# A change to a kernel

A Trainium2 kernel in raw Bass. Each change is traced through the code before it is run; then its result is given, and at the end why.

## The inputs

From the reference program:

~~~python
D_MODEL = 1024
BATCH = 1
SEQ = 1024
DEPTH = 2
DEC_BATCH = 8
DEC_SEQ = 1
PAST_LEN = 256
PAGE_SIZE = 128
MLSTM_HEADS = 4
MLSTM_DV = D_MODEL // 2 // MLSTM_HEADS
MLSTM_DK = MLSTM_DV // 2
MLSTM_CHUNK = 128
FOX_HEADS = 8
FOX_DH = D_MODEL // 2 // FOX_HEADS
Q_BLOCK = 128
RWKV_DH = 64
RWKV_HEADS = D_MODEL // RWKV_DH
RWKV_DECAY_RANK = 64
RWKV_A_RANK = 64
RWKV_G_RANK = 128
FFN_HIDDEN = -(-8 * D_MODEL // (3 * 256)) * 256
EPS = 1e-6
GN_EPS = 64e-5
IN_SIZES = (MLSTM_HEADS * MLSTM_DK, MLSTM_HEADS * MLSTM_DK, MLSTM_HEADS * MLSTM_DV, MLSTM_HEADS * MLSTM_DV,
            MLSTM_HEADS, MLSTM_HEADS, FOX_HEADS * FOX_DH, FOX_HEADS * FOX_DH, FOX_HEADS * FOX_DH, FOX_HEADS)
IN_COLS = sum(IN_SIZES)
MIX_WIDTH = MLSTM_HEADS * MLSTM_DV + FOX_HEADS * FOX_DH
kernel_name = 'mlstm_fox_rwkv7_hybrid_step'
~~~

The reference program's inputs, by name, type and shape:

~~~text
x_prompt: float32 [1, 1024, 1024]
x_sample: float32 [8, 1, 1024]
cache_fox_k: float32 [1, 20, 128, 8, 64]
cache_fox_v: float32 [1, 20, 128, 8, 64]
cache_fox_lf: float32 [1, 20, 128, 8]
state_mlstm_c: float32 [1, 8, 4, 64, 128]
state_mlstm_n: float32 [1, 8, 4, 64]
state_mlstm_m: float32 [1, 8, 4]
state_rwkv_s: float32 [1, 8, 16, 64, 64]
state_rwkv_shift: float32 [1, 8, 1024]
page_table: int32 [8, 2]
norm_g: float32 [2, 4, 1024]
hyb_w_in: float32 [1, 1024, 3088]
mlstm_i_bias: float32 [1, 4]
mlstm_f_bias: float32 [1, 4]
mlstm_out_g: float32 [1, 512]
fox_f_bias: float32 [1, 8]
hyb_w_out: float32 [1, 1024, 1024]
rwkv_mix: float32 [1, 6, 1024]
rwkv_w_r: float32 [1, 1024, 1024]
rwkv_w_k: float32 [1, 1024, 1024]
rwkv_w_v: float32 [1, 1024, 1024]
rwkv_w_o: float32 [1, 1024, 1024]
rwkv_w0: float32 [1, 1024]
rwkv_w1: float32 [1, 1024, 64]
rwkv_w2: float32 [1, 64, 1024]
rwkv_a0: float32 [1, 1024]
rwkv_a1: float32 [1, 1024, 64]
rwkv_a2: float32 [1, 64, 1024]
rwkv_g1: float32 [1, 1024, 128]
rwkv_g2: float32 [1, 128, 1024]
rwkv_k_k: float32 [1, 1024]
rwkv_k_a: float32 [1, 1024]
rwkv_r_k: float32 [1, 16, 64]
rwkv_ln_w: float32 [1, 1024]
rwkv_ln_b: float32 [1, 1024]
ffn_w_gate: float32 [2, 1024, 2816]
ffn_w_up: float32 [2, 1024, 2816]
ffn_w_down: float32 [2, 2816, 1024]
~~~

## The kernel

This version passes the check below. Parts that the changes do not touch are left out, as marked.

~~~python
import math
from contextlib import ExitStack
import numpy as np
import concourse.bass as bass
from concourse import mybir
F32 = mybir.dt.float32
F32R = mybir.dt.float32r
I32 = mybir.dt.int32
ALU = mybir.AluOpType
ACT = mybir.ActivationFunctionType
AX = mybir.AxisListType
P = 128
D = 1024
TP = 1024
NS = 8
T = TP + NS
KT = D // P
NCH = 3
CH = T // NCH
NT = TP // P
EPS = 1e-6
GN_EPS = 64e-5
HID = 2816
HT = HID // P
HG = 4
HGROUPS = HT // HG
HREST = HT - HG * HGROUPS
MH, DK, DV = 4, 64, 128
FH, DH = 8, 64
# ... lines 30 to 32 left out
START = 1
LN2 = math.log(2.0)
class Steps:
    def __init__(self, sem, names):
        self.sem, self.names = sem, list(names)
# ... lines 38 to 41 left out
    def chain(self, eng, ins, name, n=None):
        ins.then_inc(self.sem, 1)
        eng.wait_ge(self.sem, (self[name] if n is None else self.of(name, n)) + START)
class Order:
    def __init__(self, sem, names, ahead, first, end, items):
        self.sem, self.value, self.done = sem, {}, 0
# ... lines 48 to 57 left out
def decoder_step(nc, io):
    with ExitStack() as ctx:
# ... lines 60 to 68 left out
        def sem(name):
            sems.append(ctx.enter_context(nc.semaphore(name)))
            return sems[-1]
        def start(eng, part):
            for s in sems[part::5]:
                eng.sem_inc(s, START)
        def dram(name, shape):
            return nc.dram_tensor(name, shape, F32, kind="Internal").ap()
        ident = sb("ident", [P, P])
        ones = sb("ones", [P, P])
        base_xT = take(KT * T * 4)
        xT = nc.alloc_sbuf_tensor_at("xT", [P, KT, T], F32, offset=base_xT)
# ... lines 81 to 84 left out
        w_hi, w_lo = (nc.alloc_sbuf_tensor_at(n, [P, 2, KT, P], F32R, offset=slots[n]) for n in ("w_hi", "w_lo"))
# ... lines 86 to 106 left out
        gains = vecs[:, 0:64].rearrange("p (n k) -> p n k", k=KT)
        def vec(name, k):
            return vecs[:, VEC[name] + k:VEC[name] + k + 1]
        ROW = T * 4
        act_hi = at("hl", "act_hi", [P, KT, T], 0, F32R)
        act_lo = at("hl", "act_lo", [P, KT, T], KT * ROW, F32R)
        oT = at("o", "oT", [P, KT, T], 0)
        hid_hi = at("h", "hid_hi", [P, HG, T], 0, F32R)
        hid_lo = at("h", "hid_lo", [P, HG, T], HG * ROW, F32R)
        sq = at("s", "sq", [P, 2, T], 0)
        hf = at("s", "hf", [P, 2, T], 0)
        acc = at("s", "acc", [P, T], 2 * ROW)
        sg = at("s", "sg", [P, T], 2 * ROW)
        rstd = at("s", "rstd", [P, T], 3 * ROW)
        lnv = at("s", "lnv", [P, T], 4 * ROW)
        stage = at("s", "stage", [P, 2, T], 3 * ROW)
        PS = ctx.enter_context(nc.psum_tensor("PS", [P, 8, 512], F32))
# ... lines 124 to 131 left out
        w_split = [sem("w_split0"), sem("w_split1")]
        psum_full = [sem("psum_full0"), sem("psum_full1")]
        psum_free = [sem("psum_free0"), sem("psum_free1")]
        act_ready = sem("act_ready")
        hf_ready, hi_ready = sem("hf_ready"), sem("hi_ready")
        sq_ready, sq_used, ss_ready, ln_ready, rstd_ready = (
            sem(s) for s in ("sq_ready", "sq_used", "ss_ready", "ln_ready", "rstd_ready"))
        x_ready = sem("x_ready")
# ... lines 140 to 142 left out
        hid_hi_ready, hid_ready = sem("hid_hi_ready"), sem("hid_ready")
# ... lines 144 to 147 left out
        plan = {}
# ... lines 149 to 166 left out
        def setup_gpsimd(pool):
            pool.memset(w_raw[:, :, :, :], 0.0).then_inc(setup_done, 1)
            pool.memset(ident[:, :], 0.0).then_inc(setup_done, 1)
            pool.memset(ones[:, :], 1.0).then_inc(setup_done, 1)
# ... lines 171 to 198 left out
        def load_x_tensor(pe):
            pe.wait_ge(setup_done, 8 + START)
            for t in range(NT):
                pe.wait_ge(x_loaded[t * XP // NT], 16 + START)
                for half in range(2):
                    if t >= 2:
                        pe.wait_ge(xt_free[half], t - 1 + START)
# ... lines 206 to 208 left out
                    mm.then_inc(xt_full[half], 1)
# ... lines 210 to 219 left out
            nc.tensor.transpose(PS[:, 5, P:172], vec_in[0:44, 1, :], ident[0:44, 0:44]).then_inc(vec_full, 1)
        def spread_tensor(pe, b):
            n = NT // 2
            pe.wait_ge(x_squared, (n if b == 0 else NT + 1) + START)
            for t in range(n):
                mm = nc.tensor.matmul(PS[:, 6 + b, P * t:P * t + P], ss_col[:, n * b + t:n * b + t + 1].broadcast_to([P, P]), ident[:, :],
                                      start=True, stop=True)
            if b:
                mm = nc.tensor.matmul(PS[:, 4, 0:NS], ss_col[0:NS, NT:NT + 1].broadcast_to([NS, P]), ident[0:NS, 0:NS],
                                      start=True, stop=True)
            mm.then_inc(ss_spread[b], 1)
        def x_copy(eng_copy, half, t):
            src = PS[:, 2 * (t % 2) + half, :].rearrange("p (k n) -> p k n", k=4)
            return eng_copy(xT[:, 4 * half:4 * half + 4, P * t:P * t + P], src)
        def load_x_scalar(act):
# ... lines 235 to 241 left out
            for t in range(NT):
# ... lines 243 to 249 left out
                x_copy(nc.scalar.copy, 0, t).then_inc(xt_free[0], 1)
# ... lines 251 to 253 left out
            half_rstd(0, slice(0, TP // 2), PS[:, 6, :])
            act.wait_ge(xt_full[0], NT + 1 + START)
            nc.scalar.copy(xT[:, :, TP:T], PS[:, 0, 0:KT * NS].rearrange("p (k n) -> p k n", k=KT)).then_inc(xt_free[0], 1)
            half_rstd(1, slice(TP // 2, TP), PS[:, 7, :])
            half_rstd(1, slice(TP, T), PS[:, 4, 0:NS])
            act.wait_ge(x_ln, 3 + START)
            nc.scalar.activation(rstd[:, :], lnv[:, :], ACT.Exp, scale=-0.5).then_inc(rstd_ready, 1)
# ... lines 261 to 263 left out
                x_copy(nc.vector.tensor_copy, 1, t).then_inc(xt_free[1], 1)
            dve.wait_ge(vec_full, 1 + START)
            nc.vector.tensor_copy(vecs[:, :], PS[:, 5, 0:172]).then_inc(gain_in, 1)
            dve.wait_ge(xt_free[0], NT + 1 + START)
            dve.wait_ge(xt_free[1], NT + START)
        SUMMED_ON_TENSOR = (2, 4, 6)
# ... lines 270 to 279 stand in the diff
            g = KT * (n - 1) + k
            if g >= 2:
                act.wait_ge(sq_used, g - 1 + START)
            return nc.scalar.activation(squares(n, k) if len(src.shape) == 2 else chunks(squares(n, k)), src, ACT.Square).then_inc(sq_ready, 1)
        def rstd_scalar(act, n):
            nc.scalar.preload_act_table_set("natural_log_exp_and_others")
            sum_ready(act, n)
            nc.scalar.activation(chunks(lnv[:, :]), PS[:, 5:8, 0:CH] if n in DEFERRED else banks(0), ACT.Ln, bias=EPS_C, scale=1.0 / D).then_inc(ln_ready, 1)
            act.wait_ge(ln_ready, n + START)
            nc.scalar.activation(rstd[:, :], lnv[:, :], ACT.Exp, scale=-0.5).then_inc(rstd_ready, 1)
# ... lines 290 to 294 left out
        def sum_vector(dve, n, k):
            g = KT * (n - 1) + k
            dve.wait_ge(sq_ready, g + 1 + START)
            if k == 0:
                nc.vector.tensor_copy(acc[:, :], sq[:, k % 2, :]).then_inc(sq_used, 1)
            else:
# ... lines 301 to 307 stand in the diff
                pe.wait_ge(ln_ready, n - 1 + START)
                for k in range(KT):
                    pe.wait_ge(sq_ready, KT * (n - 1) + k + 1 + START)
                    for c in range(NCH):
# ... lines 312 to 321 stand in the diff
            for k in range(KT + 1):
                if k < KT:
                    if k >= 2:
                        dve.wait_ge(act_ready, KT * r + k - 1 + START)
                    make(k).then_inc(hf_ready, 1)
                if k >= 1:
                    dve.wait_ge(hf_ready, KT * made(r) + k + START)
                    dve.wait_ge(hi_ready, KT * r + k + START)
                    nc.vector.tensor_tensor(act_lo[:, k - 1, :], hf[:, (k - 1) % 2, :],
                                            act_hi[:, k - 1, :].bitcast(F32), ALU.subtract).then_inc(act_ready, 1)
        def split_scalar(act, r):
            for k in range(KT):
                act.wait_ge(hf_ready, KT * made(r) + k + 1 + START)
                nc.scalar.copy(act_hi[:, k, :], hf[:, k % 2, :]).then_inc(hi_ready, 1)
        def normed(dve, n):
            dve.wait_ge(rstd_ready, n + 1 + START)
            dve.wait_ge(gain_in, 1 + START)
            return lambda k: nc.vector.scalar_tensor_tensor(hf[:, k % 2, :], xT[:, k, :], gains[:, n, k:k + 1],
                                                            rstd[:, :], ALU.mult, ALU.mult)
        add_t = sem("add_t")
        def add_normed_vector(dve, n, m):
            dve.wait_ge(rstd_ready, n + 1 + START)
            if n == 5:
                dve.wait_ge(x_back, 16 + START)
            for k in range(KT + 1):
                if k < KT:
                    if k >= 2:
                        dve.wait_ge(x_ready, KT * m + k - 1 + START)
                    nc.vector.scalar_tensor_tensor(hf[:, k % 2, :], oT[:, k, :], gains[:, n, k:k + 1], rstd[:, :],
                                                   ALU.mult, ALU.mult).then_inc(add_t, 1)
                if k >= 1:
                    dve.wait_ge(add_t, KT * m + k + START)
                    nc.vector.tensor_tensor(xT[:, k - 1, :], xT[:, k - 1, :], hf[:, (k - 1) % 2, :],
                                            ALU.add).then_inc(x_ready, 1)
        def add_split_vector(dve, n, m, r):
            dve.wait_ge(rstd_ready, n + 1 + START)
            if n == 5:
                dve.wait_ge(x_back, 16 + START)
            for k in range(KT + 2):
                if k < KT:
                    if k >= 2:
                        dve.wait_ge(x_ready, KT * m + k - 1 + START)
                    nc.vector.scalar_tensor_tensor(hf[:, k % 2, :], oT[:, k, :], gains[:, n, k:k + 1], rstd[:, :],
                                                   ALU.mult, ALU.mult).then_inc(add_t, 1)
                if 1 <= k <= KT:
                    dve.wait_ge(add_t, KT * m + k + START)
                    nc.vector.tensor_tensor(xT[:, k - 1, :], xT[:, k - 1, :], hf[:, (k - 1) % 2, :],
                                            ALU.add).then_inc(x_ready, 1)
# ... lines 370 to 373 left out
        def gain_split_scalar(act, n, m):
            for k in range(KT):
                act.wait_ge(x_ready, KT * m + k + 1 + START)
                nc.scalar.activation(act_hi[:, k, :], xT[:, k, :], ACT.Identity, scale=gains[:, n, k:k + 1]).then_inc(hi_ready, 1)
                square_scalar(act, n, k, xT[:, k, :])
            rstd_scalar(act, n)
        def load_w(sp, u, k, src, dst=None):
            sp.wait_ge(w_split[u], k + START)
            sp.dma_start(w_raw[:, u, 0:src.shape[1], :] if dst is None else dst, src).then_inc(w_loaded[u], 16)
        def split_w(pool, u, k, kts, hi_count):
            pool.wait_ge(w_loaded[u], 16 * (k + 1) + START)
            pool.wait_ge(psum_full[u], k + START)
            pool.sem_inc(w_turn, 1)
            nc.gpsimd.tensor_copy(w_hi[:, u, 0:kts, :], w_raw[:, u, 0:kts, :]).then_inc(w_hi_done, 1)
            pool.wait_ge(w_hi_done, hi_count + START)
            nc.gpsimd.tensor_tensor(w_lo[:, u, 0:kts, :], w_raw[:, u, 0:kts, :],
                                    w_hi[:, u, 0:kts, :].bitcast(F32), ALU.subtract).then_inc(w_split[u], 1)
# ... lines 391 to 395 left out
        def tile_products(pe, u, k, hi, lo, kts, ready, ready_base):
            pe.wait_ge(w_split[u], k + 1 + START)
            pe.wait_ge(psum_free[u], k + START)
            for kt in range(kts):
                pe.wait_ge(ready, ready_base + kt + 1 + START)
# ... lines 401 to 404 left out
            mm.then_inc(psum_full[u], 1)
# ... lines 406 to 410 left out
        def load_pairs(sp, name, pairs, w, c0=0, k_off=0):
# ... lines 412 to 415 left out
        def store_scalar(act, name, pairs, dst, row0, s0, func=ACT.Copy, k_off=0):
            k0, k1 = plan[name][0] + k_off, plan[name][1] + k_off
            with act.Fori(0, pairs) as i:
                for u, k in ((0, k0), (1, k1)):
                    act.wait_ge(psum_full[u], k + i + 1 + START)
                    act.wait_ge(stored[u], (i + s0) * 16 + START)
                    nc.scalar.activation(chunks(stage[:, u, :]), banks(u), func).then_inc(psum_free[u], 1)
                    act.wait_ge(psum_free[u], k + i + 1 + START)
                    act.dma_start(dst[bass.ds(i * (2 * P) + (row0 + P * u), P), :], stage[:, u, :]).then_inc(stored[u], 16)
        def keep_scalar(act, name, n, r):
            act.wait_ge(act_ready, KT * (r + 1) + START)
            for j in range(KT):
                u = j % 2
                k = plan[name][u] + j // 2
                act.wait_ge(psum_full[u], k + 1 + START)
                square_scalar(act, n, j, banks(u))
                nc.scalar.copy(chunks(oT[:, j, :]), banks(u)).then_inc(psum_free[u], 1)
# ... lines 433 to 436 left out
        def ffn_groups(eng, body):
            with eng.Fori(0, HGROUPS) as g:
                body(g, HG)
            body(HGROUPS, HREST)
        def ffn_sync(sp, l):
            name = f"ffn{l}"
            k0, k1 = plan[name]
            wg, wu, wd = ffn_weights(l)
            def body(g, n):
                with sp.Fori(0, n) as i:
                    load_w(sp, 0, g * 8 + (i + k0), wg[:, :, bass.ds(g * (HG * P) + i * P, P)])
                    load_w(sp, 1, g * 8 + (i + k1), wu[:, :, bass.ds(g * (HG * P) + i * P, P)])
                with sp.Fori(0, KT // 2) as i:
                    for u, k in ((0, k0), (1, k1)):
                        load_w(sp, u, g * 8 + (i + (k + n)), wd[:, bass.ds(g * HG, n), bass.ds(i * (2 * P) + P * u, P)])
            ffn_groups(sp, body)
        def ffn_gpsimd(pool, l):
            k0, k1 = plan[f"ffn{l}"]
            def body(g, n):
                for count, kts, off in ((n, KT, 0), (KT // 2, n, n)):
                    with pool.Fori(0, count) as i:
# ... lines 458 to 460 left out
        def ffn_tensor(pe, l, r, norm):
            k0, k1 = plan[f"ffn{l}"]
            def first_gate():
                pe.wait_ge(ln_ready, norm - 1 + START)
                pe.wait_ge(w_split[0], k0 + 1 + START)
                pe.wait_ge(psum_free[0], k0 + START)
                pe.wait_ge(psum_free[1], k1 + START)
                for kt in range(KT):
                    pe.wait_ge(sq_ready, KT * (norm - 1) + kt + 1 + START)
                    for c in range(NCH):
                        mm = nc.tensor.matmul(PS[:, 5 + c, 0:CH], ones[:, :], squares(norm, kt)[:, CH * c:CH * c + CH], start=(kt == 0), stop=(kt == KT - 1))
                    mm.then_inc(sq_used, 1)
                    pe.wait_ge(act_ready, KT * r + kt + 1 + START)
                    for c in range(NCH):
                        for part, (w, x) in enumerate(((w_hi, act_hi), (w_hi, act_lo), (w_lo, act_hi))):
                            mm = nc.tensor.matmul(PS[:, c, 0:CH], w[:, 0, kt, :], x[:, kt, CH * c:CH * c + CH],
                                                  start=(kt == 0 and part == 0), stop=(kt == KT - 1 and part == 2))
                mm.then_inc(psum_full[0], 1)
                pe.wait_ge(ln_ready, norm + START)
                tile_products(pe, 1, k1, act_hi, act_lo, KT, act_ready, KT * r)
            def body(g, n, done=0):
# ... lines 482 to 490 stand in the diff
                body(g, HG)
            body(HGROUPS, HREST)
        def ffn_scalar(act, l, n):
            k0, k1 = plan[f"ffn{l}"]
            h0 = l * HT
            def body(g, count):
                with act.Fori(0, count) as i:
                    act.wait_ge(psum_free[0], g * 8 + (i + (k0 + 1)) + START)
                    act.wait_ge(hid_ready, g * HG + (i + h0) + START)
                    nc.scalar.activation(sg[:, :], hf[:, 1, :], ACT.Silu).then_inc(sg_ready, 1)
                    act.wait_ge(psum_free[1], g * 8 + (i + (k1 + 1)) + START)
                    nc.scalar.copy(hid_hi[:, bass.ds(i, 1), :], hf[:, 0:1, :]).then_inc(hid_hi_ready, 1)
            ffn_groups(act, body)
            act.wait_ge(hid_ready, (l + 1) * HT + START)
            for j in range(KT):
                act.wait_ge(psum_free[j % 2], HGROUPS * 8 + (k0, k1)[j % 2] + HREST + j // 2 + 1 + START)
                square_scalar(act, n, j, oT[:, j, :])
            rstd_scalar(act, n)
        def ffn_vector(dve, l, m, norm):
            k0, k1 = plan[f"ffn{l}"]
            h0 = l * HT
            dve.wait_ge(act_ready, KT * (m + 1) + START)
            nc.vector.memset(oT[:, :, :], 0.0).then_inc(o_zero, 1)
            dve.wait_ge(o_zero, l + 1 + START)
            dve.wait_ge(rstd_ready, norm + START)
            def body(g, n):
                with dve.Fori(0, n) as i:
                    dve.wait_ge(psum_full[0], g * 8 + (i + (k0 + 1)) + START)
                    dve.wait_ge(sg_ready, g * HG + (i + h0) + START)
                    nc.vector.tensor_tensor(chunks(hf[:, 1, :]), banks(0), chunks(rstd[:, :]), ALU.mult).then_inc(psum_free[0], 1)
                    dve.wait_ge(sg_ready, g * HG + (i + (h0 + 1)) + START)
                    nc.vector.tensor_tensor(sg[:, :], sg[:, :], rstd[:, :], ALU.mult).then_inc(sg_scaled, 1)
                    dve.wait_ge(sg_scaled, g * HG + (i + (h0 + 1)) + START)
                    dve.wait_ge(psum_full[1], g * 8 + (i + (k1 + 1)) + START)
                    nc.vector.tensor_tensor(chunks(hf[:, 0, :]), banks(1), chunks(sg[:, :]), ALU.mult).then_inc(psum_free[1], 1)
                    dve.wait_ge(hid_hi_ready, g * HG + (i + (h0 + 1)) + START)
                    nc.vector.tensor_tensor(hid_lo[:, bass.ds(i, 1), :], hf[:, 0:1, :],
                                            hid_hi[:, bass.ds(i, 1), :].bitcast(F32), ALU.subtract).then_inc(hid_ready, 1)
                if n == HREST:
                    return
                with dve.Fori(0, KT // 2) as i:
                    for u, k in ((0, k0), (1, k1)):
                        dve.wait_ge(psum_full[u], g * 8 + (i + (k + n + 1)) + START)
                        tile = oT[:, bass.ds(2 * i + u, 1), :].rearrange("p o (c n) -> p (o c) n", c=NCH)
                        nc.vector.tensor_tensor(tile, banks(u), tile, ALU.add).then_inc(psum_free[u], 1)
            ffn_groups(dve, body)
            for j in range(KT):
                dve.wait_ge(psum_full[j % 2], HGROUPS * 8 + (k0, k1)[j % 2] + HREST + j // 2 + 1 + START)
# ... lines 539 to 545 stand in the diff
        lfs = dram("lfs", [2, MH, NS])
        g_ig, g_lf, g_ff, g_t0, g_t1, g_b, g_M, g_wi = (
            at("h", n, [FH, T], i * ROW) for i, n in enumerate(("g_ig", "g_lf", "g_ff", "g_t0", "g_t1", "g_b", "g_M", "g_wi")))
        pack = at("o", "pack", [96, TP], 0)
        cols = at("o", "cols", [P, NT, 96], 4096)
        fresh = at("o", "fresh", [FH, TP], 7168)
# ... lines 552 to 598 left out
        def gates_cols_tensor(pe):
# ... lines 600 to 605 left out
            nc.tensor.transpose(PS[0:NS, 7, 384:384 + FH], g_ff[:, TP:T], ident[0:FH, 0:FH]).then_inc(cols_full, 1)
        def gates_scalar(act):
            row = lambda ap: ap.rearrange("p (c n) -> p c n", c=NCH)
            act.wait_ge(bias_in, 48 + START)
            act.wait_ge(psum_full[0], 1 + START)
            GA.chain(act, nc.scalar.activation(row(g_ig[0:MH, :]), PS[0:MH, 0:3, 0:CH], ACT.Identity, bias=bias_i[:, :]), "ig")
            GA.chain(act, nc.scalar.copy(row(g_t0[0:MH, :]), PS[32:32 + MH, 0:3, 0:CH]), "mf")
            nc.scalar.copy(row(g_ff[:, :]), PS[64:64 + FH, 0:3, 0:CH]).then_inc(psum_free[0], 1)
            act.wait_ge(psum_free[0], 1 + START)
# ... lines 615 to 666 left out
        def proj_stored(eng, *tiles):
            for u in range(2):
                last = [t for t in tiles if t % 2 == u]
                if last:
                    eng.wait_ge(stored[u], 16 * (max(last) // 2 + 1) + START)
# ... lines 672 to 735 left out
        d_page = [nc.alloc_sbuf_tensor_at(f"d_page{i}", [P, FH * DH], F32, offset=slots["w_hi" if i < 4 else "w_lo"] + 2048 * (i % 4)) for i in range(8)]
# ... lines 737 to 750 left out
        def ml_free(eng, name):
            r = MT.names.index(name)
            if r >= 2 and "." not in MT.names[r - 2]:
                owner = EV if MT.names[r - 2] in EV.names else EA
                eng.wait_ge(owner.sem, owner[MT.names[r - 2]] + START)
            elif r >= 2:
# ... lines 757 to 759 left out
                eng.wait_ge(owner.sem, owner[kept] + START)
            else:
                eng.wait_ge(cols_done, 3 + START)
# ... lines 763 to 803 left out
        def sample_tensor(pe, x):
# ... lines 805 to 819 left out
            if x == 30:
                ml_free(pe, "HM")
                pe.wait_ge(EV.sem, EV["hn"] + START)
                nc.tensor.transpose(PS[:, ml_bank("HM"), 0:BH], d_hn[:, :], ident[0:BH, 0:BH]).then_inc(MT.sem, 1)
        def sample_scalar(act, x):
            if x in (2, 3, 4):
                act.wait_ge(MT.sem, MT[f"X{x - 2}"] + START)
                nc.scalar.copy(d_tm1[:, 512 * (x - 2):512 * (x - 1)], PS[0:NS, ml_bank(f"X{x - 2}"), :]).then_inc(EA.sem, 1)
            if x == 12:
                act.wait_ge(MT.sem, MT["REP"] + START)
                nc.scalar.copy(d_rep[:, :], PS[:, ml_bank("REP"), 0:DV + 3]).then_inc(EA.sem, 1)
# ... lines 831 to 840 left out
        def sample_vector(dve, x):
            c = lambda ins, name: EV.chain(dve, ins, name)
            tt, ts, stt = nc.vector.tensor_tensor, nc.vector.tensor_scalar, nc.vector.scalar_tensor_tensor
# ... lines 844 to 1456 left out
        def fox_vector(dve):
# ... lines 1458 to 1474 left out
            def sample(j):
                c = lambda ins, name: FV.chain(dve, ins, name)
                tt, ts, stt = nc.vector.tensor_tensor, nc.vector.tensor_scalar, nc.vector.scalar_tensor_tensor
# ... lines 1478 to 1556 left out
        RW = {n: i * D for i, n in enumerate("rkvsag")}
# ... lines 1558 to 1578 left out
        def act_free(eng, n, k):
# ... lines 1580 to 1582 left out
            elif k == KT - 1:
                u, count = (0, 1) if n < 3 else (1, 4)
# ... lines 1585 to 1619 left out
        def mixes_sync(sp):
# ... lines 1621 to 1629 left out
            for i, rows in enumerate((slice(0, 4), slice(4, KT))):
                sp.dma_start(xkeep[:, rows.start * T:rows.stop * T], xT[:, rows, :].rearrange("p k t -> p (k t)")).then_inc(x_kept[i], 16)
            k0, k1 = plan["a_g"]
            load_w(sp, 0, k0, kt_of("rwkv_g1"))
            sp.wait_ge(w_split[1], k1 + START)
# ... lines 1635 to 1664 left out
        def mixes_tensor(pe):
            def tile(n, u, k, full, also=lambda kt: None):
                pe.wait_ge(w_split[u], k + 1 + START)
                pe.wait_ge(psum_free[u], k + START)
                for kt in range(KT):
                    pe.wait_ge(act_ready, KT * (R0 + n) + kt + 1 + START)
# ... lines 1671 to 1674 left out
                    mm.then_inc(full if kt == KT - 1 else act_used, 1)
                    also(kt)
            def second(n, j):
                rows = LORA[n][2]
                hi, lo = (g2_hi[:, j, :], g2_lo[:, j, :]) if n == 2 else (w_hi[rows, 1, j, :], w_lo[rows, 1, j, :])
                if j == 0:
# ... lines 1681 to 1683 left out
                    else:
                        pe.wait_ge(w_split[1], plan["a_wa"][1] + 1 + START)
                        pe.wait_ge(psum_free[1], plan["a_wa"][1] + START)
# ... lines 1687 to 1718 left out
        def mixes_scalar(act):
            def hi(n, ks):
                for k in ks:
# ... lines 1722 to 1724 left out
                    nc.scalar.copy(act_hi[:, k, :], hf[:, k % 2, :]).then_inc(hi_ready, 1)
            def first(n):
# ... lines 1727 to 1731 left out
                else:
                    act.wait_ge(psum_full[0], k0 + 1 + START)
                if n == 2:
                    act.wait_ge(lora_ready, 2 + START)
                done, count = (lora_free, 1) if n == 0 else (psum_free[0], k0 + 1)
                nc.scalar.activation(chunks(lora[:, :])[rows], PS[rows, 0:3, 0:CH], func).then_inc(done, 1)
                act.wait_ge(done, count + START)
            def rounded(n):
# ... lines 1740 to 1745 left out
                nc.scalar.copy(lora_hi[rows, :], lora[rows, :]).then_inc(lora_hi_ready, 1)
            def keep(n, j):
# ... lines 1748 to 1762 left out
                if n == 1 and j == KT - 1:
                    act.sem_inc(psum_full[1], 1)
                    act.sem_inc(psum_free[1], 1)
            def store(n, u, i, k, row):
                act.wait_ge(psum_full[u], k + i + 1 + START)
                act.wait_ge(stored[u], (i + (S0 + 4 * (n - 3))) * 16 + START)
                nc.scalar.copy(chunks(stage[:, u, :]), banks(u)).then_inc(psum_free[u], 1)
                act.wait_ge(psum_free[u], k + i + 1 + START)
# ... lines 1771 to 1807 left out
        def mixes_vector(dve):
            h0, a0 = KT * made(R0), KT * R0
            for g in range(KT * len(MIXES) + 1):
# ... lines 1811 to 1818 left out
                if g >= 1:
# ... lines 1820 to 1824 left out
                    nc.vector.tensor_tensor(act_lo[:, k, :], hf[:, k % 2, :], act_hi[:, k, :].bitcast(F32), ALU.subtract).then_inc(act_ready, 1)
# ... lines 1826 to 1836 left out
        half = lambda e: slice(DH * e, DH * e + DH)
# ... lines 1838 to 1900 left out
        GM = Steps(sem("b_masks"), [f"bd{m}{x}" for m in (2, 4, 8, 16, 32, 64) for x in "ab"] + ["strict"] + [f"{x}{m}" for m in (1, 2, 4, 8, 16) for x in ("lev", "up")]
                   + "incl cen ones reset S".split())
        VM = Steps(sem("b_ic_done"), "i0 l0 l1 l2 l3 l4 cen oka".split())
        quad = lambda i: slice(32 * i, 32 * i + 32)
        item = lambda n: (n // NG, n % NG)
        wide = lambda ap: ap.rearrange("p q t -> p (q t)")
        bank = lambda b: PS[:, b, :].rearrange("p (q t) -> p q t", q=GP)
# ... lines 1908 to 1916 left out
        def scan_sync(sp):
# ... lines 1918 to 1923 left out
            for k in range(-4, ITEMS + 1):
                n, o = k + 4, k - 1
                if n < ITEMS:
                    c, g = item(n)
                    part = lambda name: tile(rw[RW[name] + W4 * g:RW[name] + W4 * g + W4, P * c:P * c + P])
# ... lines 1929 to 1931 left out
                    for name in "skar":
                        sp.dma_start(f_in[name][:, n % 2, :, :], part(name)).then_inc(in_a[n % 2], 16)
# ... lines 1934 to 1936 left out
                    for name in "vg":
                        sp.dma_start(f_in[name][:, n % 2, :, :], part(name)).then_inc(in_b[n % 2], 16)
                if n == 1:
                    sp.wait_ge(SC["region"], 1 + START)
                    for name in "rkavsg":
                        sp.dma_start(z_in[name][:, :, :], tile(rw[RW[name]:RW[name] + D, TP:T])).then_inc(SC["z_in"], 16)
# ... lines 1943 to 1949 stand in the diff
                            sp.dma_start(e_all[64 * kb + 32 * (q // 2):64 * kb + 32 * (q // 2) + 32, :, 32 * (q % 2):32 * (q % 2) + 32],
                                         e_tr[32 * q:32 * q + 32, :, kb, :]).then_inc(e_rows_in, 16)
                if k == ITEMS - 1:
                    sp.wait_ge(QV.sem, QV[f"s2.{VP - 1}"] + START)
                    for j in range(4):
# ... lines 1955 to 1975 left out
        def blocks_gpsimd(pool):
            for i in range(NZ):
                pool.wait_ge(z_out[i], 16 * 24 // NZ + START)
            for m in (2, 4, 8, 16, 32, 64):
                view = d_bd[m][:, :].rearrange("p (q i) -> p q i", i=m)
                GM.chain(pool, pool.affine_select(out=view, in_=ones[:, :].rearrange("p (q i) -> p q i", i=m), compare_op=ALU.is_ge, fill=0.0,
# ... lines 1982 to 1984 left out
            GM.chain(pool, pool.affine_select(out=m_strict[:, :], in_=ones[:, :], compare_op=ALU.is_ge, fill=0.0,
                                              base=-1, pattern=[[1, P]], channel_multiplier=-1), "strict")
        def levels_gpsimd(pool):
# ... lines 1988 to 1991 left out
            GM.chain(pool, pool.affine_select(out=m_incl[:, :], in_=ones[:, :], compare_op=ALU.is_ge, fill=0.0,
                                              base=0, pattern=[[1, P]], channel_multiplier=-1), "incl")
            GM.chain(pool, nc.gpsimd.tensor_scalar(m_cen[:, :], m_bd64[:, :], -1.0 / DH, None, ALU.mult), "cen")
            GM.chain(pool, pool.memset(m_reset[:, :, :], 1.0), "ones")
            GM.chain(pool, pool.memset(m_reset[:, :, 0:1], 0.0), "reset")
        def masks_vector(dve):
            tt, ts = nc.vector.tensor_tensor, nc.vector.tensor_scalar
# ... lines 1999 to 2004 left out
        def scan_gpsimd(pool):
            tt = nc.gpsimd.tensor_tensor
            for u in range(2):
                pool.wait_ge(psum_full[u], plan["out1"][u] + START)
# ... lines 2009 to 2067 left out
        def scan_tensor(pe):
# ... lines 2069 to 2092 left out
            for u in range(2):
                pe.wait_ge(psum_free[u], plan["out1"][u] + START)
# ... lines 2095 to 2104 left out
                        pe.wait_ge(BV.sem, BV.of("S", n - 1))
# ... lines 2106 to 2260 left out
            pe.wait_ge(BV.sem, BV.of("S", ITEMS - 1))
# ... lines 2262 to 2265 left out
        def scan_scalar(act):
# ... lines 2267 to 2269 left out
            for k in range(-2, ITEMS + 1):
# ... lines 2271 to 2273 left out
                def keep_T(m):
                    of = s if m == 2 else i
                    act.wait_ge(BP.sem, BP.of(f"pT{m}", of))
                    nc.scalar.copy(wide(i_T[:, :, :]), PS[:, 2, 0:32 * GH]).then_inc(BA.sem, BA.turn(f"t{m}", of))
# ... lines 2278 to 2335 left out
                if live_s:
                    act.wait_ge(BP.sem, BP.of("ptV", s))
                    nc.scalar.copy(t_V[:, s % 3, :], PS[:, 4, :]).then_inc(BA.sem, BA.turn("tV", s))
# ... lines 2339 to 2344 left out
                    nc.scalar.copy(g_N[:, x, :, :], two_banks(0)).then_inc(BA.sem, BA.turn("n", s))
                if live_i:
                    act.wait_ge(BP.sem, BP.of("pT32", i))
                    nc.scalar.copy(wide(i_T[:, :, :]), PS[:, 2, 0:32 * GH]).then_inc(BA.sem, BA.turn("t32", i))
                if live_s:
                    act.wait_ge(BP.sem, BP.of("ptB", s))
                    nc.scalar.copy(t_B[:, x, :], PS[:, 4, :]).then_inc(BA.sem, BA.turn("tB", s))
                if live_i:
                    act.wait_ge(BP.sem, BP.of("pX32", i))
                    act.wait_ge(BG.sem, BG.of("diag", i))
                    nc.scalar.copy(i_Xa[quad(1), :, quad(0)], PS[quad(1), 3, 0:32 * GH].rearrange("p (h t) -> p h t", t=32)).then_inc(BA.sem, BA.turn("w21", i))
# ... lines 2356 to 2359 left out
                    nc.scalar.copy(wide(i_T64[half(1), :, :]), PS[half(1), 2, :]).then_inc(BA.sem, BA.turn("t64", i))
                if live_n:
# ... lines 2362 to 2364 left out
                    nc.scalar.copy(q_y[:, :, :], bank(5)).then_inc(BA.sem, BA.turn("y", n))
                if live_s:
# ... lines 2367 to 2373 left out
                    nc.scalar.copy(t_K[:, x, :], PS[:, 4, :]).then_inc(BA.sem, BA.turn("tK", s))
                    keep_T(2)
                    act.wait_ge(BP.sem, BP.of("pRK", s))
                    nc.scalar.copy(g_RK[:, x, :, :], two_banks(0)).then_inc(BA.sem, BA.turn("rkc", s))
            for g in range(NG):
                act.wait_ge(SC["s_turned"], g + 1 + START)
                nc.scalar.copy(s_kept[g], PS[0:DH, 6 + g, :]).then_inc(SC["s_copied"], 1)
# ... lines 2381 to 2426 left out
        def scan_vector(dve):
            tt, ts, stt = nc.vector.tensor_tensor, nc.vector.tensor_scalar, nc.vector.scalar_tensor_tensor
            column = lambda ap: ap.rearrange("p (q o) -> p q o", o=1)
            dve.wait_ge(SC["region"], 1 + START)
            for k in range(-2, ITEMS + 1):
# ... lines 2432 to 2442 left out
                if live_s:
# ... lines 2444 to 2448 left out
                    ts(column(c_mid[:, s % 4, :]), f_cs[:, :, P - 1:P], 0.5, None, ALU.mult).then_inc(BV.sem, BV.turn("mid", s))
# ... lines 2450 to 2464 left out
                if k == 1:
                    dve.wait_ge(ZT.sem, ZT["ss"] + START)
                    ts(z_ns[:, :, :], PS[:, 4, 0:8 * NS].rearrange("p (k t) -> p k t", t=NS), 1e-24, None, ALU.max).then_inc(ZV.sem, 1)
# ... lines 2468 to 2489 left out
                if live_s:
                    dve.wait_ge(BP.sem, BP.of("pkk", s))
                    ts(f_ns[:, :, :], bank(4), 1e-24, None, ALU.max).then_inc(BV.sem, BV.turn("ss", s))
# ... lines 2493 to 2519 left out
                    tt(new, new, column(c_D[:, n % 2, :]).broadcast_to([P, GP, DH]), ALU.mult).then_inc(BV.sem, BV.turn("S", n))
# ... lines 2521 to 2550 left out
                    tt(g_RB[:, x, :, :], two_banks(0), every(m_incl, GH), ALU.mult).then_inc(BV.sem, BV.turn("rb", s))
                if live_i:
                    dve.wait_ge(BP.sem, BP.of("pX64", i))
                    nc.vector.tensor_copy(i_XT[half(0), :, DH:P], PS[half(0), 3, :].rearrange("p (h t) -> p h t", t=DH)).then_inc(BV.sem, BV.turn("tr", i))
        y_out = at("h", "y_out", [P, NT, D], 0)
# ... lines 2556 to 2583 stand in the diff
                    sp.dma_start(io["y_sample"][:, 0, :], ys_out[:, :]).then_inc(y_stored, 16)
            sp.wait_ge(y_stored, 16 * (NT + 1) + START)
            sp.wait_ge(sh_stored, 32 + START)
        block = ctx.enter_context(nc.Block())
        @block.sync
        def _(sp):
# ... lines 2590 to 2605 left out
            sp.dma_start(xT[:, :, :].rearrange("p k t -> p (k t)"), xkeep[:, :]).then_inc(x_back, 16)
# ... lines 2607 to 2647 left out
        def _(act):
# ... lines 2649 to 2657 left out
            ffn_scalar(act, 0, 3)
            stats_scalar(act, 4, xT, lambda eng, k: eng.wait_ge(x_ready, 1 * KT + k + 1 + START))
            shift_scalar(act)
            mixes_scalar(act)
            scan_scalar(act)
            mix_split_scalar(act, 9, 1)
# ... lines 2664 to 2670 stand in the diff
            load_x_vector(dve)
            split_vector(dve, 0, normed(dve, 0))
            gates_vector(dve)
            gates_cols_vector(dve)
            hybrid_vector(dve)
            fox_vector(dve)
# ... lines 2677 to 2679 left out
            ffn_vector(dve, 0, 2, 3)
            add_normed_vector(dve, 3, 1)
            shift_vector(dve)
            mixes_vector(dve)
            scan_vector(dve)
            mix_split_vector(dve, 9, 1)
# ... lines 2686 to 2693 stand in the diff
    'rwkv_w_o', 'rwkv_w0', 'rwkv_w1', 'rwkv_w2', 'rwkv_a0', 'rwkv_a1', 'rwkv_a2', 'rwkv_g1', 'rwkv_g2',
    'rwkv_k_k', 'rwkv_k_a', 'rwkv_r_k', 'rwkv_ln_w', 'rwkv_ln_b', 'ffn_w_gate', 'ffn_w_up', 'ffn_w_down']
_OUTS = [('y_prompt', (1, 1024, 1024)), ('y_sample', (8, 1, 1024)), ('p_fox_k', (1, 1, 1024, 8, 64)),
    ('p_fox_v', (1, 1, 1024, 8, 64)), ('p_fox_lf', (1, 1, 1024, 8)), ('p_mlstm_c', (1, 1, 4, 64, 128)),
    ('p_mlstm_n', (1, 1, 4, 64)), ('p_mlstm_m', (1, 1, 4)), ('p_rwkv_s', (1, 1, 16, 64, 64)),
# ... lines 2699 to 2701 left out
def kernel(**inputs):
# ... lines 2703 to 2712 left out
    for i, (name, shape) in enumerate(_OUTS):
# ... lines 2714 to 2717 left out
~~~

## The check

Each version is built for the chip and then run in the instruction-level simulator with its race detector on. The run must end, and the outputs must be finite and agree with the reference within bounds. A version can fail by a data race, a semaphore race, a deadlock, NaN or inf, wrong values, a read of memory that it has not written, or a refusal by the build. The simulator fills memory that was never written with NaN and refuses most reads of bytes that still belong to an earlier tile.

## Change 1, to the kernel above

~~~diff
--- before.py
+++ after.py
@@ -270,10 +270,7 @@
         DEFERRED = (2, 6)
         sg_ready, sg_scaled = sem("gate_silu"), sem("gate_scaled")
         def sum_ready(eng, n):
-            if n in SUMMED_ON_TENSOR:
-                eng.wait_ge(sq_used, KT * n + START)
-            else:
-                eng.wait_ge(ss_ready, sum(x not in SUMMED_ON_TENSOR for x in range(1, n + 1)) + START)
+            eng.wait_ge(sq_used, KT * n + START)
         def squares(n, k):
             return (acc, lnv)[k % 2][:, :] if n in SUMMED_ON_TENSOR else sq[:, k % 2, :]
         def square_scalar(act, n, k, src):
@@ -301,7 +298,7 @@
                 dve.wait_ge(sq_used, g + START)
                 nc.vector.tensor_tensor(acc[:, :], acc[:, :], sq[:, k % 2, :], ALU.add).then_inc(sq_used, 1)
         def stats_vector(dve, n):
-            for k in range(KT):
+            for k in range(KT - 1):
                 sum_vector(dve, n, k)
         def stats_tensor(pe, n):
             if n in SUMMED_ON_TENSOR:
@@ -312,10 +309,13 @@
                         mm = nc.tensor.matmul(PS[:, c, 0:CH], ones[:, :], squares(n, k)[:, CH * c:CH * c + CH], start=(k == 0), stop=(k == KT - 1))
                     mm.then_inc(sq_used, 1)
                 return
-            pe.wait_ge(sq_used, KT * n + START)
+            pe.wait_ge(sq_used, KT * n - 1 + START)
             for c in range(NCH):
-                mm = nc.tensor.matmul(PS[:, c, 0:CH], ones[:, :], acc[:, CH * c:CH * c + CH], start=True, stop=True)
-            mm.then_inc(ss_ready, 1)
+                nc.tensor.matmul(PS[:, c, 0:CH], ones[:, :], acc[:, CH * c:CH * c + CH], start=True, stop=False)
+            pe.wait_ge(sq_ready, KT * n + START)
+            for c in range(NCH):
+                mm = nc.tensor.matmul(PS[:, c, 0:CH], ones[:, :], squares(n, KT - 1)[:, CH * c:CH * c + CH], start=False, stop=True)
+            mm.then_inc(sq_used, 1)
         def made(r):
             return r - (r > 1) - (r > 2) - (r > 9) - (r > 10)
         def split_vector(dve, r, make):
@@ -482,9 +482,24 @@
                 with pe.Fori(done, n) as i:
                     for u, k in ((0, k0), (1, k1)):
                         tile_products(pe, u, g * 8 + (i + k), act_hi, act_lo, KT, act_ready, KT * r)
-                with pe.Fori(0, KT // 2) as i:
+                if n == HREST:
+                    down_pair(g, n)
+                with pe.Fori(1 if n == HREST else 0, KT // 2) as i:
                     for u, k in ((0, k0), (1, k1)):
                         tile_products(pe, u, g * 8 + (i + (k + n)), hid_hi, hid_lo, n, hid_ready, g * HG + l * HT)
+            def down_pair(g, n):
+                for u, k in ((0, k0), (1, k1)):
+                    pe.wait_ge(w_split[u], g * 8 + k + n + 1 + START)
+                    pe.wait_ge(psum_free[u], g * 8 + k + n + START)
+                for kt in range(n):
+                    pe.wait_ge(hid_ready, g * HG + l * HT + kt + 1 + START)
+                    for u in range(2):
+                        for c in range(NCH):
+                            for part, (w, x) in enumerate(((w_hi, hid_hi), (w_hi, hid_lo), (w_lo, hid_hi))):
+                                mm = nc.tensor.matmul(PS[:, 3 * u + c, 0:CH], w[:, u, kt, :], x[:, kt, CH * c:CH * c + CH],
+                                                      start=(kt == 0 and part == 0), stop=(kt == n - 1 and part == 2))
+                        if kt == n - 1:
+                            mm.then_inc(psum_full[u], 1)
             first_gate()
             body(0, HG, 1)
             with pe.Fori(1, HGROUPS) as g:
@@ -539,7 +554,6 @@
                 nc.vector.tensor_tensor(chunks(oT[:, j, :]), banks(j % 2), chunks(oT[:, j, :]), ALU.add).then_inc(psum_free[j % 2], 1)
                 if j:
                     sum_vector(dve, norm, j - 1)
-            sum_vector(dve, norm, KT - 1)
         mix = dram("mix", [D, T])
         mrow = dram("mrow", [2, MH, TP])
         frow = dram("frow", [FH, TP])
@@ -1943,7 +1957,7 @@
                 if k == 1:
                     for j in range(4):
                         sp.dma_start(e_S[32 * j:32 * j + 32, :, :], state_rows(io["state_rwkv_s"], j)).then_inc(e_S_in, 16)
-                if k == 5:
+                if k == 4:
                     sp.wait_ge(ZV.sem, ZV["tr"] + START)
                     for q in range(4):
                         for kb in range(2):
@@ -2556,28 +2570,52 @@
         ys_out = at("s", "ys_out", [NS, D], 0)
         y_full, y_free = [sem("y_full0"), sem("y_full1")], [sem("y_free0"), sem("y_free1")]
         y_stored = sem("y_stored")
+        y_term, y_made = sem("y_term"), sem("y_made")
+        Y_PARTS = (slice(0, TP // 2), slice(TP // 2, T))
+        def y_part(t):
+            return 0 if t < NT // 2 else 1
+        y_free_last = sem("y_free_last")
+        def y_copied(half, t):
+            return (y_free_last, t - NT // 2 + 1) if half == 1 and t >= NT // 2 else (y_free[half], t + 1)
+        def y_freed(eng, half, t):
+            s, count = y_copied(half, t)
+            eng.wait_ge(s, count + START)
+        def y_vector(dve):
+            dve.wait_ge(rstd_ready, 8 + START)
+            for p, cols in enumerate(Y_PARTS):
+                for k in range(KT + 1):
+                    q = KT * p + k
+                    if k < KT:
+                        if q >= 2:
+                            dve.wait_ge(y_made, q - 1 + START)
+                        nc.vector.scalar_tensor_tensor(hf[:, q % 2, cols], oT[:, k, cols], gains[:, 7, k:k + 1], rstd[:, cols],
+                                                       ALU.mult, ALU.mult).then_inc(y_term, 1)
+                    if k >= 1:
+                        dve.wait_ge(y_term, q + START)
+                        nc.vector.tensor_tensor(xT[:, k - 1, cols], xT[:, k - 1, cols], hf[:, (q - 1) % 2, cols], ALU.add).then_inc(y_made, 1)
         def y_tensor(pe):
-            pe.wait_ge(x_ready, 4 * KT + START)
+            pe.wait_ge(ln_ready, 7 + START)
             for t in range(NT + 1):
+                pe.wait_ge(y_made, KT * (y_part(t) + 1) + START)
                 for half in range(2):
-                    if t >= 1:
-                        pe.wait_ge(y_free[half], t + START)
+                    if t >= 2:
+                        y_freed(pe, half, t - 2)
                     n = P if t < NT else NS
                     for k in range(4):
-                        mm = nc.tensor.transpose(PS[0:n, half, P * k:P * k + P], xT[:, 4 * half + k, P * t:P * t + n], ident[:, :])
+                        mm = nc.tensor.transpose(PS[0:n, 2 * (t % 2) + half, P * k:P * k + P], xT[:, 4 * half + k, P * t:P * t + n], ident[:, :])
                     mm.then_inc(y_full[half], 1)
-        def y_copy(eng, half, copy):
-            eng.wait_ge(x_ready, 4 * KT + START)
-            for t in range(NT + 1):
-                eng.wait_ge(y_full[half], t + 1 + START)
-                if t < NT:
-                    copy(y_out[:, t, 512 * half:512 * half + 512], PS[:, half, :]).then_inc(y_free[half], 1)
-                else:
-                    copy(ys_out[:, 512 * half:512 * half + 512], PS[0:NS, half, :]).then_inc(y_free[half], 1)
+        def y_copy(eng, halves, copy, ts):
+            for t in ts:
+                for half in halves(t):
+                    eng.wait_ge(y_full[half], t + 1 + START)
+                    if t < NT:
+                        copy(y_out[:, t, 512 * half:512 * half + 512], PS[:, 2 * (t % 2) + half, :]).then_inc(y_copied(half, t)[0], 1)
+                    else:
+                        copy(ys_out[:, 512 * half:512 * half + 512], PS[0:NS, 2 * (t % 2) + half, :]).then_inc(y_copied(half, t)[0], 1)
         def y_sync(sp):
             for t in range(NT + 1):
                 for half in range(2):
-                    sp.wait_ge(y_free[half], t + 1 + START)
+                    y_freed(sp, half, t)
                 if t < NT:
                     sp.dma_start(io["y_prompt"][0, P * t:P * t + P, :], y_out[:, t, :]).then_inc(y_stored, 16)
                 else:
@@ -2664,7 +2702,7 @@
             keep_scalar(act, "out1", 5, 9)
             gain_split_scalar(act, 6, 2)
             ffn_scalar(act, 1, 7)
-            y_copy(act, 0, nc.scalar.copy)
+            y_copy(act, lambda t: (0, 1) if t < NT // 2 else (0,), nc.scalar.copy, range(NT + 1))
         @block.vector
         def _(dve):
             start(dve, 4)
@@ -2686,8 +2724,8 @@
             stats_vector(dve, 5)
             add_split_vector(dve, 5, 2, 10)
             ffn_vector(dve, 1, 10, 7)
-            add_normed_vector(dve, 7, 3)
-            y_copy(dve, 1, nc.vector.tensor_copy)
+            y_vector(dve)
+            y_copy(dve, lambda t: (1,), nc.vector.tensor_copy, range(NT // 2, NT + 1))
 _INS = ['x_prompt', 'x_sample', 'cache_fox_k', 'cache_fox_v', 'cache_fox_lf', 'state_mlstm_c', 'state_mlstm_n',
     'state_mlstm_m', 'state_rwkv_s', 'state_rwkv_shift', 'page_table', 'norm_g', 'hyb_w_in', 'mlstm_i_bias',
     'mlstm_f_bias', 'mlstm_out_g', 'fox_f_bias', 'hyb_w_out', 'rwkv_mix', 'rwkv_w_r', 'rwkv_w_k', 'rwkv_w_v',
~~~

### Trace

1. Hunks in order.
 - `sum_ready`: ACT now always waits `sq_used >= KT*n`; `ss_ready` goes unused.
 - `stats_vector`: k runs 0..6.
 - `stats_tensor`: PE waits `sq_used` 8n-1, writes PS banks 0..2 from `acc`, waits `sq_ready` 8n, adds `sq[:,1,:]`, increments `sq_used`.
 - `ffn_tensor`: `down_pair` computes the first two down tiles of the last group together, banks 0..5.
 - `ffn_vector`: the k=7 sum is dropped.
 - `scan_sync`: the `e_all` block moves from k=5 to k=4.
 - Output stage: `y_vector` in two column parts; new `y_term`, `y_made`, `y_free_last`; PSUM banks 0..3 alternate with t; copies shared by ACT and DVE.
 - The ACT and DVE calls follow.

2. `sq_used` counts. For a vector-summed norm (3, for instance) DVE increments for k=0..6, taking 16 to 23. PE waits 23, then raises it to 24. ACT's `sum_ready` waits 24. Can a DVE increment of the next vector norm mix with PE's? DVE needs `sq_ready` from ACT squares issued after `rstd_scalar`, which has waited for PE's increment. The total per norm stays 8, so `g - 1` in `square_scalar` still means the same row.

3. The two-part sum. Each bank c of 0..2 gets `start=True, stop=False`, then `start=False, stop=True`. The groups lie in separate banks, so one start does not clear another's bits (the Trainium skill's PSUM page clears a single bank). `squares(n, 7)` is `sq[:,1,:]`, written by the eighth square and covered by `sq_ready >= 8n`. `hf` shares bytes with `sq`; DVE's next `hf` writes follow `rstd_ready`, hence the PE read. Values are right.

4. Are banks 0..2 free when the first three matmuls start? For norms 3 and 7, `ffn_vector` reads `banks(j % 2)`. The last read of banks 0..2 is j=6, incrementing `psum_free[0]`; ACT's square j=6 waits for that increment; DVE's sum k=6 waits for the square; PE waits for the sum. Closed for those norms.

5. The same question for norm 5, where `keep_scalar(act, "out1", 5, 9)` and `stats_vector(dve, 5)` are printed. ACT per tile: `square_scalar(act, n, j, banks(u))`, then `nc.scalar.copy(chunks(oT[:, j, :]), banks(u)).then_inc(psum_free[u], 1)`. For j=6, u=0, so both read banks 0..2.
 - Square 6 raises `sq_ready` to 39.
 - DVE `sum_vector` k=6, g=38, waits `sq_ready >= 39` and `sq_used >= 38`, then raises `sq_used` to 39.
 - PE waits `sq_used >= 39` and writes banks 0..2 with `start=True`.
 Nothing in that chain waits for the copy of j=6, which comes after the square on ACT.

6. What ordered it before? PE waited `sq_used >= 40`, whose last increment needed square 7. Square 7 stands behind copy 6 on ACT, and the Trainium skill's PSUM page calls ScalarE's queue strict FIFO; its completion therefore follows the copy. The new `pe.wait_ge(sq_ready, KT * n)` restores this edge only for the second three matmuls, after banks 0..2 have already been overwritten.

7. Could an earlier PE wait cover copy 6? The last tile before the sum is j=7, u=1; `tile_products` waits `w_split[1]`, `psum_free[1]` and `ready`. `psum_free[1]` at that index is copy 5, before copy 6. `w_split[1]` comes from `split_w`, gated by `w_loaded` and `psum_full`; neither implies copy 6. Tile 7's duration normally leaves the copy time to finish, but that is timing, not order. The PE call site and the remaining lines of `keep_scalar` are left out; no printed line supplies a `psum_free[0]` wait, and `stats_tensor` is contiguous in the diff. PE write against ACT read of bank 0 is therefore unordered. Norm 1 probably has the same shape, but its call is not printed.

8. `down_pair`: HREST = 22 - 20 = 2, g=5. It waits `w_split[u]` and `psum_free[u]` at index 40+k+2, and `hid_ready` at 20+l*22+1, then +2. The DVE increments for those are raised in the first loop of `body`, before the down tiles. u=0 fills banks 0..2 and u=1 banks 3..5, each raising its own `psum_full`. `Fori(1, 4)` continues at 40+k+3. DVE's j loop expects 40+k+2+j//2+1, which matches. Both weight halves depend only on earlier `psum_full` values, so no cycle shows.

9. The move to k=4: `ZV["tr"]` is produced in omitted lines. By k=4 the queue has issued loads up to n=8, while DVE's printed loop starts at -2. Whether `tr` needs a later load cannot be settled here.

10. `y_vector`: q runs 0..15; `hf[:, q%2, cols]` is rewritten after `y_made >= q-1`, the add of q-2. Parts are columns 0..511 and 512..1031; PE waits 8 for t<4 and 16 for t=4..8. x columns for t=3 end at 511, so part 0 suffices.

11. Output banks: t=0 uses 0 and 1, t=1 uses 2 and 3, t=2 waits for t=0's copies. At t=8 PE waits t=6: `y_free[0]` 7 and `y_free_last` 3, and DVE increments the latter for t=4,5,6. `y_free[1]` is raised only by ACT for t=0..3. No semaphore has two unordered writers. `ys_out` overlaps `hf[:,0,:]`, but t=8 follows `y_made` 16. `y_out` overwrites hidden rows after all down matmuls. Operands are fp32 SBUF and PSUM on ACT and DVE, legal. Three more semaphores are taken; the total is not printed.

12. Ranking. The output stage, the counters and the paired down tiles hold. The weak point is the early bank write of step 5: the sum's first half starts after square 6 and DVE's add, not after ACT's copy 6 out of the same banks. A detector that works from semaphore order should report it at the first norm with `keep_scalar`. The forecast is a data race in PSUM, with doubt left by omitted PE lines and by the comfortable timing.

Verdict before the run: it fails with a data race (chance of passing: 30 in 100).

### Result

The version failed with a data race.

~~~text
PsumBankConflict: PSUM bank conflict (core 0): PE WRITE(PS) and the earlier Activation READ(PS) both use PSUM bank 0, partitions 0-31, and nothing orders them: the earlier instruction is Activation instruction #373 and engine PE is only synchronized with Activation instructions through #372.
Prior Instruction I-19782 : ACT TensorCopy out=[dt.float32@oT_59_set+6192:[[8256, 128], [1, 1032]]] in=[dt.float32@PS_set:[[4096, 128], [512, 3], [1, 344]]]  update:S[psum_free0]++1
Current Instruction I-7194 :  PE Matmult wait:S[sq_used]>=8 out=[dt.float32@PS_set:[[4096, 128], [1, 344]]] in=[dt.float32@acc_64_set:[[1032, 128], [1, 344]], dt.float32@ones_50_set:[[128, 128], [1, 128]]] start_tensor_calc=True stop_tensor_calc=False tile_size=(128, 128) tile_position=(0, 0) 
  Fil
~~~

## Trying a fix

Steps 5 to 7 found it, and step 7's guess about norm 1 is confirmed: PE's `sq_used>=8` is 8*1-1 plus `START`. The ACT copy into oT+6192, 6*1032, is copy 6, #373; PE is synchronized only through #372. Copying before an `oT` square orders both norms.

~~~diff
--- before.py
+++ after.py
@@ -429,6 +429,7 @@
                 k = plan[name][u] + j // 2
                 act.wait_ge(psum_full[u], k + 1 + START)
-                square_scalar(act, n, j, banks(u))
                 nc.scalar.copy(chunks(oT[:, j, :]), banks(u)).then_inc(psum_free[u], 1)
+                act.wait_ge(psum_free[u], k + 1 + START)
+                square_scalar(act, n, j, oT[:, j, :])
             rstd_scalar(act, n)
         def ffn_weights(l):
~~~

Square 6 now waits for copy 6, so the chain through DVE's sum to PE's `sq_used` wait covers every read of banks 0 to 2. The square takes the same fp32 values from `oT`, as `ffn_scalar` does, and all counts stay. The new wait depends only on ACT's own preceding copy, so it closes no cycle. The main doubt is a hidden second fault, above all the `ZV["tr"]` wait moved to k=4. Chance of passing: 72 in 100.

The patched version passed the check.

The pass confirms the order copy 6, square 6, sum, PE write for norms 1 and 5, in the simulator; the patched version was not run on a chip. It cures the fault and keeps the early matmuls. It gives up the squares that ran ahead of their copies. Swapping only j = 6 would be enough, since the sum overwrites banks 0 to 2 alone. The k=4 move passed only with the rest.

## Why change 1 failed

The rule is from the Trainium skill's PSUM page: two engines on one bank and quadrant must be ordered, reads included. A wait on a compute instruction's increment covers the compute instructions that it stands behind on its engine, and the increment of a square does not cover a copy issued after it on the same engine. Before the change, the eighth count of `sq_used` needed square 7, which ACT issues after copy 6. On a chip an overlap gives error 1004 and bad data; whether the timing overlaps is not run.

The trace in hindsight. The forecast was right, and steps 5 and 6 decided it. The trace worked norm 5, while the run stopped at norm 1, as step 7 thought probable. Step 7's remark on tile 7's duration is a guess, and its view of the PE call site rests on left-out lines, as does step 9. The patched version's pass settles, in the simulator only, the doubt that step 9 left open.

To carry over. When a reduction is started one term earlier, check whether the dropped or lowered wait also ordered another engine's read of the PSUM banks being overwritten, here a copy queued after the square that now releases the matmul.
